# A change to a kernel

A Trainium2 kernel in raw Bass. Each change is traced through the code before it is run; then its result is given, and at the end why.

## The inputs

From the reference program:

~~~python
D_MODEL = 1024
BATCH = 1
SEQ = 1024
DEPTH = 2
N_MIXERS = 2
PLE_DIM = 256
CONV_DIM = D_MODEL
CONV_WIDTH = 31
HEAD_DIM = 64
HEADS_PER_GROUP = 8
DILATION_GROUPS = ((128, 1), (512, 4), (2048, 16))
N_GROUPS = len(DILATION_GROUPS)
QKV_DIM = N_GROUPS * HEADS_PER_GROUP * HEAD_DIM
ATTN_OUT_DIM = HEADS_PER_GROUP * HEAD_DIM
BLOCK = 128
ROPE_THETA = 500000.0
ROT_DIM = HEAD_DIM // 4
EPS = 1e-6
NEG_INF = -1e30
N_CONV_LAYERS = (DEPTH + 1) // 2
N_ATTN_LAYERS = DEPTH // 2
OUT_SCALE = (2.0 * DEPTH) ** -0.5
PLE_SCALE = 0.5
DEPTH_2 = 1
GRID_W = 64
NA_HEADS = 8
NA_HEAD_DIM = 64
NA_WIDTH = NA_HEADS * NA_HEAD_DIM
NA_ROWS = 8
NA_COLS = 16
RET_HEADS = 4
RET_QK_DIM = 64
RET_V_DIM = 2 * RET_QK_DIM
RET_QK_WIDTH = RET_HEADS * RET_QK_DIM
RET_V_WIDTH = RET_HEADS * RET_V_DIM
RET_CHUNK = 128
ROPE_BASE = 10000.0
MIX_WIDTH = NA_WIDTH + RET_V_WIDTH
IN_WIDTH = 3 * NA_WIDTH + 2 * RET_QK_WIDTH + 2 * RET_V_WIDTH
D_FF = 4 * D_MODEL
NEG = -1e30
F32 = jnp.float32
def setup_inputs(seed=0):
    out = dict(first_inputs(seed))
    for name, value in second_inputs(seed + 1).items():
        if name != "x":
            out[name + "_2"] = value
    return out
def setup_inputs(seed=0):
    import zlib
    import numpy as np
    out = dict(_drawn_inputs(seed))
    spreads = {}
    factors = {'norm_g': 8.0,
     'conv_dw_b': 6.37,
     'conv_ln_g': 8.0,
     'conv_ln_b': 8.0,
     'attn_q_norm': 8.0,
     'attn_k_norm': 8.0,
     'ple_norm_g': 64.0,
     'na_rpb_2': 200.0,
     'ret_norm_gain_2': 51.17,
     'norm_mix_2': 10.303,
     'norm_mlp_2': 51.744,
     'norm_final_2': 19.182}
    for name, (base, spread) in spreads.items():
        noise = np.random.default_rng([zlib.crc32(name.encode()), seed]).standard_normal(out[name].shape)
        drawn = base * np.exp(spread * noise) if base else spread * noise
        out[name] = __import__('jax').numpy.asarray(drawn.astype(out[name].dtype))
    for name, factor in factors.items():
        out[name] = (out[name] * factor).astype(out[name].dtype)
    return out
~~~

## The kernel

This version passes the check below. Parts that the changes do not touch are left out, as marked.

~~~python
from collections import defaultdict
from contextlib import ExitStack, contextmanager
import concourse.bass as bass
from concourse import mybir
F32 = mybir.dt.float32
F32R = mybir.dt.float32r
I32 = mybir.dt.int32
ALU = mybir.AluOpType
ACT = mybir.ActivationFunctionType
AX = mybir.AxisListType
P = 128
D = 1024
T = 1024
KT = D // P
HALF = 512
PLE_K = 2
CONV_W = 31
PAD = CONV_W - 1
HD = 64
ROT_HALF = HD // 8
PAIRS = 4
GROUPS = 3
BLOCKS = T // P
GRID_W = 64
NA_ROWS = 8
RET_HEADS = 4
# ... lines 27 to 29 left out
SCALE = HD**-0.5
# ... lines 31 to 33 left out
RPB_COLS = 2 * 16 - 1
RPB_ROW = RPB_COLS * GRID_W
RPB_HEAD = (2 * NA_ROWS - 1) * RPB_ROW
TWO_PI_PARTS = (6.28125, 0.0019350051879882812, 3.0199157663446e-07)
POOL_TAPS = 10
# ... lines 39 to 52 left out
NA_KEYS = [(0, 4, False), (0, 4, False), (0, 5, True), (1, 5, True), (2, 5, True), (3, 5, True),
           (4, 4, False), (4, 4, False)]
NA_ALL = 14
NA_INNER = 10
# ... lines 57 to 62 left out
        self.cd = 0
        self.ab = 0
    def now(self, name, back=0):
        at = self.base[name] - back
        for i, per in self.loops:
            at = i * per.get(name, 0) + at
        return at
    def next(self, name, n=1):
        self.base[name] += n
        return self.now(name)
# ... lines 73 to 83 left out
class Region:
    def __init__(self, nc, *spans):
        self.nc, self.spans = nc, [list(s) for s in spans]
    def take(self, name, shape, dt=F32):
        n = 4
        for x in shape[1:]:
            n *= x
        for span in self.spans:
            if span[1] - span[0] >= n:
                at = span[0]
                span[0] += -(-n // 32) * 32
                self.at = at
                return self.nc.alloc_sbuf_tensor_at(name, shape, dt, offset=at)
        raise ValueError(f"no room for {name}")
def build(nc, x, p, positions, vecs, dw, w, wp, rpb, decay, masks, na_masks, rot, mats, diffs, stats_dram, out):
    with ExitStack() as ctx:
# ... lines 100 to 103 left out
        S = Semaphores()
        base = -(-nc.sbuf_base // 64) * 64
        end = nc.sbuf_usable_end
        KB = 1024
# ... lines 108 to 113 left out
        HB = split_pair("HB", HB0, KT)
# ... lines 115 to 121 left out
        ones = rm.take("ones", [P, P])
# ... lines 123 to 125 left out
        eps = rm.take("eps", [P, 1])
# ... lines 127 to 132 left out
        def col(name, k=0, n=1):
            return vec[:, VEC[name] + k:VEC[name] + k + n]
        def dcol(name, k):
            return vec[:, bass.ds(k + VEC[name], 1)]
# ... lines 137 to 172 left out
        YS = split_pair("YS", HB0 + 32 * KB, PAIRS)
        rmix = Region(nc, (HA0, HB0), (free0, end))
        mix = rmix.take("mix", [P, KT, T])
        nqT, nkT, nvT = (rmix.take(n, [P, T]) for n in ("nqT", "nkT", "nvT"))
        nV = rmix.take("nV", [P, BLOCKS, P])
        na_mask = rmix.take("na_mask", [P, NA_ALL + NA_INNER, GRID_W])
        bias = [rmix.take(f"bias{h}", [P, NA_ALL + NA_INNER, GRID_W]) for h in range(2)]
        nO = rmix.take("nO", [P, BLOCKS, 2, HD])
        NK = 5 * P
        nsc = [rmix.take(f"nsc{i}", [P, NK]) for i in range(2)]
        npt = [rmix.take(f"npt{i}", [P, NK]) for i in range(2)]
# ... lines 184 to 199 stand in the diff
        OC = T - HD
        block = ctx.enter_context(nc.Block())
        UNITS = [(h, b) for h in range(2) for b in range(BLOCKS)]
        def attn_keys(g, b):
            own = (b, 1, P if g < 2 else 2 * P)
            if (g == 0 and b > 0) or (g == 1 and b % 2):
# ... lines 206 to 223 left out
        def _(sp):
            n = Tally()
            def weight_pair(t):
                for q in range(2):
                    sp.wait_ge(S[f"w_ready{q}"], n.now(f"w_ready{q}"))
# ... lines 229 to 233 left out
            sp.dma_start(ones[:, :], mats[0]).then_inc(S["ones_loaded"], 16)
# ... lines 235 to 238 left out
            sp.dma_start(ident[:, :], mats[1]).then_inc(S["ident_loaded"], 16)
            sp.dma_start(head_ones[:, :], mats[2]).then_inc(S["head_ones_loaded"], 16)
            sp.dma_start(perm[:, :], mats[3]).then_inc(S["perm_loaded"], 16)
# ... lines 242 to 249 left out
        def _(pool):
            n = Tally()
            def settle():
                pool.sem_inc(S["pool_settled"], 1)
# ... lines 254 to 309 left out
        def _(pe):
            n = Tally()
            def take_ab():
                b = n.ab
                n.ab ^= 1
                pe.wait_ge(S[f"ab_free{b}"], n.now(f"ab_free{b}"))
                n.next(f"ab_free{b}")
                return b
            def take_cd():
                b = n.cd
                n.cd ^= 1
                pe.wait_ge(S[f"cd_free{b}"], n.now(f"cd_free{b}"))
                n.next(f"cd_free{b}")
                return b
            def products(b, q, h, ks, w0=0, first=True, last=True):
                hi, lo = h
                for k in ks:
                    for step, (wt, act) in enumerate(((w_hi[q], hi), (w_hi[q], lo), (w_lo[q], hi))):
                        for c in range(2):
                            cols = slice(c * HALF, (c + 1) * HALF)
                            op = pe.matmul(AB[b][:, cols], wt[:, w0 + k, :], act[:, k, cols],
                                           start=(first and k == ks[0] and step == 0),
                                           stop=(last and k == ks[-1] and step == 2))
                return op
            def linear(q, h, pre=None):
                pe.wait_ge(S[f"w_ready{q}"], n.next(f"w_ready{q}"))
                b = take_ab()
                for k in range(KT):
                    if pre:
                        pre(k)
                    op = products(b, q, h, [k], first=(k == 0), last=(k == KT - 1))
                op.then_inc(S[f"lin_done{q}"], 1)
                return b
            def column_sums(src, m, b, first=True, last=True, ps=CD):
                for c in range(2):
                    cols = slice(c * HALF, (c + 1) * HALF)
                    op = pe.matmul(ps[b][:, cols], m[:, :], src[:, cols], start=first, stop=last)
                return op
# ... lines 348 to 403 left out
            def turn(src, count):
                b = take_cd()
                for c in range(count):
                    op = pe.transpose(CD[b][:, c * P:(c + 1) * P], src(c), ident[:, :])
                return b, op
# ... lines 409 to 447 left out
            def dilated(g, q):
# ... lines 449 to 452 left out
                for u in range(BLOCKS + 2):
# ... lines 454 to 475 left out
                    if u >= 2:
                        k0, nk, _ = attn_keys(g, u - 2)
                        pe.wait_ge(S["turned_copied"], n.next("turned_copied"))
                        for h in range(2):
                            for c in range(nk):
                                at = (h * nk + c) * P
# ... lines 482 to 495 left out
            def kv(q):
                linear_around(q ^ 1, KT // 2, lambda: head_squares("q"))
                linear_around(q, 3, lambda: head_squares("k"))
            def combine():
                pe.wait_ge(S["O_scaled"], n.next("O_scaled"))
                b = take_cd()
                for c in range(2):
# ... lines 503 to 508 left out
                    for i, (g, blk, dst, sel) in enumerate(todo):
                        op = pe.matmul(dst, O[:, g, blk, :], sel, start=(i == 0), stop=(i == len(todo) - 1),
                                       skip_group_check=True)
# ... lines 512 to 549 left out
            opening(0, HB)
            with n.loop(pe, PAIRS // 2, w_ready0=3, w_ready1=3, ab_free0=3, ab_free1=3, cd_free0=18, cd_free1=18,
                        scores_out=32, probs_ready=32, turned_copied=32, nO_scaled=2):
                def turn_out():
                    pe.wait_ge(S["nO_scaled"], n.next("nO_scaled"))
                    turn(lambda c: nO[:, c, :, :].rearrange("p h d -> p (h d)"), BLOCKS)[1] \
                        .then_inc(S["combined"], 1)
                for t in range(2):
                    linear(t ^ 1, HB)
                    if t == 1:
                        turn_out()
# ... lines 561 to 619 stand in the diff
            def down():
                def u_ready(k):
                    pe.wait_ge(S["u_ready"], n.next("u_ready"))
                linear(0, HB, pre=u_ready)
                for t in range(1, KT):
                    linear(t % 2, HB)
            opening(0, HA)
            for t in range(1, KT):
                linear(t % 2, HA)
            down()
            with n.loop(pe, FF_CHUNKS - 1, w_ready0=8, w_ready1=8, ab_free0=8, ab_free1=8, u_ready=KT):
# ... lines 631 to 635 left out
        def _(act):
            n = Tally()
            def settle():
                if n.loops:
                    act.sem_inc(S["act_settled"], 1)
            def after(name):
                act.wait_ge(S[name], n.next(name))
            def pass_ab(count=1):
                for _ in range(count):
                    n.next(f"ab_free{n.ab}")
                    n.ab ^= 1
            def after_ab():
                b = n.ab
                n.ab ^= 1
                act.wait_ge(S[f"ab_free{b}"], n.next(f"ab_free{b}"))
            def next_cd():
                b = n.cd
                n.cd ^= 1
                n.next(f"cd_free{b}")
                return b, S[f"cd_free{b}"]
            def next_ab():
                b = n.ab
                n.ab ^= 1
                n.next(f"ab_free{b}")
                return b, S[f"ab_free{b}"]
            def inverse_root(dst, b, scale, done, ps=CD, free="cd_free"):
                act.activation(dst, ps[b][:, :], ACT.Ln, scale=scale, bias=eps[:, :]).then_inc(S[f"{free}{b}"], 1)
                act.wait_ge(S[f"{free}{b}"], n.now(f"{free}{b}"))
                act.activation(dst, dst, ACT.Exp, scale=-0.5).then_inc(S[done], 1)
            def norm_stats():
                after("stats_done")
                b, _ = next_cd()
                inverse_root(rstd[:, :], b, 1.0 / D, "rstd_ready")
            def absorb(gain, hi, xs):
                settle()
                act.activation(hi, xs, ACT.Identity, scale=gain).then_inc(S["hi_ready"], 1)
# ... lines 672 to 692 left out
            def tap_products(u, c, part):
# ... lines 694 to 700 left out
                for j in range(TAP_ENDS[part], TAP_ENDS[part + 1]):
                    at = CONV_W - POOL_TAPS + j
# ... lines 703 to 705 left out
                    act.activation(tap_out[j % 2][:, :], ypad[u][:, at:at + T], ACT.Identity,
                                   scale=act_dw[:, at:at + 1]).then_inc(S["tap_product"], 1)
# ... lines 708 to 845 left out
            def roots(between=None):
                for name, src, root, dst in (("q", q_in, q_root, qT), ("k", k_in, k_root, kT)):
# ... lines 848 to 857 left out
                    b, _ = next_cd()
# ... lines 859 to 862 left out
            def pair(j, last):
# ... lines 864 to 869 left out
                for g in range(GROUPS):
# ... lines 871 to 875 left out
                    for src, dst in stats_moves(st[:, g], g, g):
                        act.dma_start(dst, src).then_inc(S["stats_stored"], 16)
# ... lines 878 to 883 left out
                act.activation(cw[:, 0, :], cw[:, 0, :], ACT.Exp).then_inc(S["share_ready"], 1)
# ... lines 885 to 888 left out
            with n.loop(act, PAIRS - 1, ab_free0=5, ab_free1=5, cd_free0=17, cd_free1=17, q_sum=3, k_sum=3,
                        q_gained=3, k_gained=3, scores_out=24,
                        v_turned=3, turned=24, unit_done=24, probs_ready=24, stats_stored=80, stats_seen=240,
# ... lines 892 to 895 left out
            act.wait_ge(S[f"cd_free{b}"], n.now(f"cd_free{b}"))
            for k in range(PAIRS):
                act.copy(YS[0][:, k, :], y_at[:, k, :]).then_inc(S["ys_hi"], 1)
# ... lines 899 to 902 left out
            def load_bias(pair):
                for h in range(2):
                    for d0, count, at in ((1, NA_ALL, 0), (3, NA_INNER, NA_ALL)):
                        for par in (1, 0):
                            row = (pair * 2 + h) * RPB_HEAD + ((d0 - par) * RPB_ROW + RPB_COLS // 2)
                            src = bass.AP(tensor=rpb.tensor, offset=row,
# ... lines 909 to 913 left out
            with n.loop(act, PAIRS // 2, ab_free0=3, ab_free1=3, cd_free0=18, cd_free1=18, scores_out=32, v_turned=2,
                        turned=32, unit_done=32, combined=2) as i:
                for t in range(2):
# ... lines 917 to 919 left out
                    pass_ab(3)
                    attention(lambda bq: NA_KEYS[bq][:2], nsc, npt, nV,
                              lambda h, bq, w: nst[:, h, w, bq:bq + 1])
                    if t == 0:
                        load_bias(pair + 1)
                    after("combined")
                    b, free = next_cd()
# ... lines 927 to 995 stand in the diff
            norm_stats()
            def up():
                for t in range(KT):
                    after_ab()
                    act.wait_ge(S["u_ready"], n.now("u_ready"))
                    n.next("u_ready")
                    act.activation(sq[:, :], ta[:, :], ACT.Square).then_inc(S["u_sq"], 1)
                    act.wait_ge(S["u_sq"], n.next("u_sq"))
                    act.copy(HB[0][:, t, :], sq[:, :]).then_inc(S["u_hi"], 1)
            with n.loop(act, FF_CHUNKS - 1, ab_free0=8, ab_free1=8, u_sq=KT, u_ready=KT):
                up()
                pass_ab(KT)
            up()
            act.wait_ge(S["u_ready"], n.now("u_ready"))
            for k in range(KT):
# ... lines 1011 to 1013 left out
                act.activation((sq, ta)[k % 2][:, :], X[:, k, :], ACT.Square).then_inc(S["sq_ready"], 1)
# ... lines 1015 to 1020 left out
        def _(dve):
            n = Tally()
            def after(name, count=1):
                dve.wait_ge(S[name], n.next(name, count))
            def next_ab():
                b = n.ab
                n.ab ^= 1
                n.next(f"ab_free{b}")
                return b, S[f"ab_free{b}"]
            def next_cd():
                b = n.cd
                n.cd ^= 1
                n.next(f"cd_free{b}")
                return b, S[f"cd_free{b}"]
            def settle():
                if n.loops:
                    dve.sem_inc(S["dve_settled"], 1)
            def step(op):
                op.then_inc(S["dve_step"], 1)
                dve.wait_ge(S["dve_step"], n.next("dve_step"))
            def absorb(gain, h, k, xs):
                after("hi_ready")
                dve.scalar_tensor_tensor(h[1][:, k, :], xs, gain, h[0][:, k, :].bitcast(F32), ALU.mult,
                                         ALU.subtract).then_inc(S["h_ready"], 1)
                after("sq_ready")
                dve.wait_ge(S["ssum_added"], n.now("ssum_added"))
# ... lines 1047 to 1064 left out
            def evacuate(dst, q, ps=None):
                after(f"lin_done{q}")
                b, free = next_ab()
                dve.tensor_tensor(dst, AB[b][:, :] if ps is None else ps(AB[b]),
                                  rstd[:, :] if ps is None else ps(rstd), ALU.mult).then_inc(free, 1)
                return b
# ... lines 1071 to 1233 left out
                dve.tensor_tensor(src[:, :], src[:, :], cosT[:, :], ALU.mult).then_inc(S["dve_step"], 1)
# ... lines 1235 to 1268 left out
            def pair(j, last):
# ... lines 1270 to 1304 left out
                dve.tensor_tensor(y_at[:, j, :], CD[b][:, :], y_at[:, j, :], ALU.mult).then_inc(free, 1)
                dve.wait_ge(free, n.now(f"cd_free{b}"))
# ... lines 1307 to 1309 left out
            with n.loop(dve, PAIRS - 1, ab_free0=5, ab_free1=5, cd_free0=17, cd_free1=17, lin_done0=5, lin_done1=5,
                        q_swapped=192, k_swapped=192, q_root_ready=3, k_root_ready=3, dve_step=34, scores_done=24,
                        turned=24, unit_done=24, stats_seen=240, share_ready=1, gate_silu=1, combined=1) as j:
                pair(j, last=False)
            pair(PAIRS - 1, last=True)
            for k in range(PAIRS):
                dve.wait_ge(S["ys_hi"], k + 1)
                dve.tensor_tensor(YS[1][:, k, :], y_at[:, k, :], YS[0][:, k, :].bitcast(F32),
                                  ALU.subtract).then_inc(S["ys_ready"], 1)
# ... lines 1319 to 1324 left out
            with n.loop(dve, PAIRS // 2, ab_free0=3, ab_free1=3, cd_free0=18, cd_free1=18, lin_done0=3, lin_done1=3,
                        bias_loaded=256, dve_step=6, scores_done=32, turned=32, unit_done=32):
                for t in range(2):
# ... lines 1328 to 1333 left out
                    def bias_of(h, bq):
                        k0, nk, inner = NA_KEYS[bq]
                        r0 = NA_ALL if inner else 2 * (k0 - bq) + 6
                        return bias[h][:, r0:r0 + 2 * nk, :].rearrange("p r c -> p (r c)")
                    attention(lambda bq: NA_KEYS[bq][:2], nsc, bias_of, lambda h, bq: nO[:, bq, h, :],
                              lambda h, bq, w: nst[:, h, w, bq:bq + 1])
                    for b in range(2):
                        dve.wait_ge(S[f"cd_free{b}"], n.now(f"cd_free{b}"))
                    step(dve.reciprocal(nst[:, :, 1, :], nst[:, :, 1, :]))
                    scale = nst[:, :, 1, :].rearrange("p h b -> p b h").unsqueeze(3)
                    dve.tensor_tensor(nO[:, :, :, :], nO[:, :, :, :], scale.to_broadcast([P, BLOCKS, 2, HD]),
                                      ALU.mult).then_inc(S["nO_scaled"], 1)
                    next_cd()
# ... lines 1347 to 1426 stand in the diff
            def up():
                for t in range(KT):
                    after(f"lin_done{t % 2}")
                    b, free = next_ab()
                    dve.scalar_tensor_tensor(ta[:, :], AB[b][:, :], 0.0, rstd[:, :], ALU.max,
                                             ALU.mult).then_inc(free, 1)
                    after("u_hi")
                    dve.tensor_tensor(HB[1][:, t, :], sq[:, :], HB[0][:, t, :].bitcast(F32),
                                      ALU.subtract).then_inc(S["u_ready"], 1)
            def down(t):
                after(f"lin_done{t % 2}")
                b, free = next_ab()
                dve.tensor_tensor(X[:, t, :], X[:, t, :], AB[b][:, :], ALU.add).then_inc(free, 1)
# ... lines 1440 to 1445 left out
            for t in range(KT + 1):
                if t < KT:
                    down(t)
                if t >= 1:
                    after("sq_ready")
                    dve.wait_ge(S["ssum_added"], n.now("ssum_added"))
                    dve.tensor_tensor(ssum[:, :], ssum[:, :], (sq, ta)[(t - 1) % 2][:, :],
                                      ALU.add).then_inc(S["ssum_added"], 1)
# ... lines 1454 to 1456 left out
            for k in DVE_OUT:
                dve.scalar_tensor_tensor(X[:, k, :], X[:, k, :], col("final", k), rstd[:, :], ALU.mult,
                                         ALU.mult).then_inc(S["out_ready"], 1)
def _tables():
# ... lines 1461 to 1467 left out
    row, c = i // GRID_W, i % GRID_W
    first = np.clip(c - 8, 0, GRID_W - 16)
    k = np.arange(GRID_W)
    seen = (k[None, :] >= first[:, None]) & (k[None, :] < first[:, None] + 16)
    rows = np.arange(-4, 6)
# ... lines 1473 to 1475 left out
    na_masks = np.where(np.concatenate([every, inner], axis=1), 0, NEG).astype(f32)
    inv = 1.0 / (f32(10000.0) ** (np.arange(0, HD, 2, dtype=f32) / f32(HD)))
    ang = (inv.astype(f32)[i % HD % (HD // 2)][:, None] * np.arange(T, dtype=f32)[None, :]).astype(f32)
    rot = np.stack([np.cos(ang.astype(np.float64)), np.sin(ang.astype(np.float64))]).astype(f32)
    def swap(half):
        m = np.zeros((P, P), f32)
        for o in range(P):
            d = o % HD
            if d < half:
                m[o + half, o] = -1.0
            elif d < 2 * half:
# ... lines 1487 to 1495 stand in the diff
    return masks, na_masks, rot, mats, diffs, inv_freq
def _layout(a):
    import numpy as np
    def tiles(m):
        kk, mm = m.shape
        return np.ascontiguousarray(m.reshape(kk // P, P, mm // P, P).transpose(2, 1, 0, 3))
    masks, na_masks, rot, mats, diffs, inv_freq = _tables()
    ci, ai, wi = tiles(a["conv_w_in"][0]), tiles(a["attn_w_in"][0]), tiles(a["w_in_2"][0])
# ... lines 1504 to 1506 left out
    ao = ao.reshape(4, 2, P, 4, P).transpose(0, 2, 1, 3, 4).reshape(4, P, KT, P)
    w = []
    for c in range(KT):
        w += [ci[c], ci[KT + c]] + ([ci[2 * KT + c - 1]] if c else [])
    w += [ci[3 * KT - 1]]
    w += list(tiles(a["conv_w_out"][0])) + list(ple[0])
    for j in range(PAIRS):
        w += [ai[k * 12 + g * 4 + j] for g in range(GROUPS) for k in range(3)] + [ai[36 + j]]
# ... lines 1515 to 1523 stand in the diff
    w = np.stack(w).reshape(N_W, P, KT * P)
    def cols(v):
        return v.reshape(-1, P).T
    vecs = np.concatenate(
        [cols(v) for v in (a["norm_g"][0], a["ple_norm_g"][0], a["norm_g"][1], a["ple_norm_g"][1], a["norm_mix_2"][0],
# ... lines 1529 to 1535 stand in the diff
        "positions": a["positions"],
        "vecs": vecs,
        "dw": a["conv_dw"][0].reshape(CONV_W, KT, P).transpose(2, 1, 0),
# ... lines 1539 to 1545 stand in the diff
def kernel(**inputs):
    import numpy as np
    from concourse import bacc
    from concourse.bass_utils import run_bass_kernel_spmd
    arrays = _layout({k: np.asarray(v) for k, v in inputs.items()})
    nc = bacc.Bacc("TRN2", target_bir_lowering=False, num_devices=1)
    args = {k: nc.dram_tensor(k + "_dram", v.shape, mybir.dt.from_np(v.dtype), kind="ExternalInput").ap()
# ... lines 1553 to 1558 left out
~~~

## The check

Each version is built for the chip and then run in the instruction-level simulator with its race detector on. The run must end, and the outputs must be finite and agree with the reference within bounds. A version can fail by a data race, a semaphore race, a deadlock, NaN or inf, wrong values, a read of memory that it has not written, or a refusal by the build. The simulator fills memory that was never written with NaN and refuses most reads of bytes that still belong to an earlier tile.

## Change 1, to the kernel above

~~~diff
--- before.py
+++ after.py
@@ -184,16 +184,32 @@
         nst = rmix.take("nst", [P, 2, 2, BLOCKS])
         rqT = nqT
         rr = Region(nc, (HA0 + 36 * KB, HB0), (free0, end))
-        rkT, rtmp, rcos, rsin = (rr.take(n, [P, T]) for n in ("rkT", "rtmp", "rcos", "rsin"))
-        rV = rr.take("rV", [P, BLOCKS, P])
-        SPAN = T + (BLOCKS - 1) * P
-        decay_t = rr.take("decay_t", [P, SPAN])
-        sd = rr.take("sd", [P, 2, T])
-        d_neg = Region(nc, (rr.at, rr.at + 8 * KB)).take("d_neg", [P, SPAN])
-        lg = rr.take("lg", [P, 2, RET_HEADS])
-        r_root, r_m1 = (rr.take(n, [P, T]) for n in ("r_root", "r_m1"))
-        def lg_col(way, head):
-            return lg[:, way, bass.ds(head, 1)]
+        rkT, qs = (rr.take(n, [P, T]) for n in ("rkT", "qs"))
+        rV = [rr.take(f"rV{h}", [P, BLOCKS, P]) for h in range(2)]
+        r_m1, KZ, sd, sd_sq = [], [], [], []
+        for h in range(2):
+            KZ.append(rr.take(f"KZ{h}", [P, BLOCKS, P]))
+            r_m1.append(Region(nc, (rr.at, rr.at + 4 * KB)).take(f"r_m1{h}", [P, T]))
+        for h in range(2):
+            sd.append(rr.take(f"sd{h}", [P, BLOCKS, P]))
+            sd_sq.append(Region(nc, (rr.at, rr.at + 4 * KB)).take(f"sd_sq{h}", [P, T]))
+        in_sd = Region(nc, (rr.at, rr.at + 4 * KB))
+        steps = in_sd.take("steps", [P, 2 * P + 2])
+        d_neg = in_sd.take("d_neg", [P, P])
+        rcos = rr.take("rcos", [P, T])
+        St = [Region(nc, (rr.at, rr.at + 4 * KB)).take("St0", [P, BLOCKS, P])]
+        rsin = rr.take("rsin", [P, T])
+        St.append(Region(nc, (rr.at, rr.at + 4 * KB)).take("St1", [P, BLOCKS, P]))
+        tab = rr.take("tab", [P, 2 * RET_HEADS * P + 3 * RET_HEADS])
+        TAB_X, TAB_Z = RET_HEADS * P, 2 * RET_HEADS * P
+        centre = rr.take("centre", [P, P])
+        lg = rr.take("lg", [P, 4, RET_HEADS])
+        def lg_col(row, head):
+            return lg[:, row, head:head + 1]
+        def by_chunk(t):
+            return t[:, :].rearrange("p (c i) -> p c i", c=BLOCKS)
+        def every_chunk(at):
+            return tab[:, at:at + P].unsqueeze(1).to_broadcast([P, BLOCKS, P])
         p_a, p_b = side("A", HA0), side("B", HB0)
         AB = [ctx.enter_context(nc.psum_tensor(f"ps_{n}", [P, T], F32)) for n in "AB"]
         CD = [ctx.enter_context(nc.psum_tensor(f"ps_{n}", [P, T], F32)) for n in "CD"]
@@ -561,59 +577,93 @@
                     linear(t, HB)
                     neighbourhood(t ^ 1)
                 turn_out()
+            def evacuated(b):
+                pe.wait_ge(S[f"ab_free{b}"], n.now(f"ab_free{b}"))
+            def chunk(t, c, rows=slice(0, P)):
+                return t[rows, c * P:(c + 1) * P]
+            def centred_turn(v):
+                b = take_cd()
+                for c in range(BLOCKS):
+                    op = pe.matmul(chunk(CD[b], c), chunk(v, c), centre[:, :], start=True, stop=True)
+                op.then_inc(S["v_turned"], 1)
+            def chunk_states(h):
+                b = take_cd()
+                for c in range(BLOCKS):
+                    op = pe.matmul(chunk(CD[b], c), KZ[h][:, c, :], rV[h][:, c, :], start=True, stop=True)
+                op.then_inc(S["kv_done"], 1)
+            def head_outs():
+                ob = [CD[take_cd()], CD[take_cd()]]
+                for h in range(2):
+                    for c in range(BLOCKS):
+                        pe.matmul(chunk(ob[h], c), rV[h][:, c, :], sd[h][:, c, :], start=(c % 4 == 0), stop=False,
+                                  skip_group_check=True)
+                pe.wait_ge(S["xi_ready"], n.next("xi_ready", 2))
+                pe.wait_ge(S["state_ready"], n.next("state_ready", 2))
+                fwd, bwd = slice(0, HD), slice(HD, P)
+                for q, hf, hb in ((rqT, 0, 1), (qs, 1, 0)):
+                    for c in range(BLOCKS):
+                        if c > 0:
+                            op = pe.matmul(chunk(ob[hf], c), St[hf][fwd, c, :], chunk(q, c, fwd), start=False,
+                                           stop=(hf == 1 and c % 4 == 3), skip_group_check=True)
+                        if c < BLOCKS - 1:
+                            op = pe.matmul(chunk(ob[hb], c), St[hb][bwd, c, :], chunk(q, c, bwd), start=False,
+                                           stop=(hb == 0 and c in (3, 6)), skip_group_check=True)
+                op.then_inc(S["out_done"], 1)
+            def head_vars():
+                for h in range(2):
+                    pe.wait_ge(S["r_sq_ready"], n.next("r_sq_ready"))
+                    column_sums(sd_sq[h], ones, take_cd()).then_inc(S["r_var"], 1)
+            def mix_part(b, q, ks):
+                for k in ks:
+                    pe.wait_ge(S["mix_ready"], k + 1)
+                    op = products(b, q, HB, [k], first=(k == 0), last=(k == KT - 1))
+                return op
+            pe.wait_ge(S["centre_loaded"], 16)
             for i in range(RET_HEADS // 2):
-                def evacuated(b):
-                    pe.wait_ge(S[f"ab_free{b}"], n.now(f"ab_free{b}"))
+                last = i == RET_HEADS // 2 - 1
+                v_in = [mix[:, PAIRS + 2 * i + h, :] for h in range(2)]
                 bk = linear(1, HB)
                 evacuated(bk ^ 1)
                 column_sums(rqT, perm, take_cd()).then_inc(S["rq_swapped"], 1)
+                bv = linear(0, HB)
                 evacuated(bk)
                 column_sums(rkT, perm, take_cd()).then_inc(S["rk_swapped"], 1)
-                bv = linear(0, HB)
                 linear(1, HB)
                 evacuated(bv)
-                turned, op = turn(lambda c: rtmp[:, c * P:(c + 1) * P], BLOCKS)
-                op.then_inc(S["v_turned"], 1)
-                v_copied = n.now(f"cd_free{turned}")
-                pe.wait_ge(S["rqk_ready"], n.next("rqk_ready"))
-                for h in range(2):
-                    rows = slice(HD * h, HD * h + HD)
-                    slots = []
-                    for jt in range(BLOCKS + 1):
-                        if jt < BLOCKS:
-                            b = take_ab()
-                            slots.append(b)
-                            for c in range(2):
-                                cols = slice(c * HALF, (c + 1) * HALF)
-                                op = pe.matmul(AB[b][:, cols], rkT[rows, jt * P:(jt + 1) * P], rqT[rows, cols],
-                                               start=True, stop=True)
-                            op.then_inc(S["rs_done"], 1)
-                        if jt == 1:
-                            pe.wait_ge(S[f"cd_free{turned}"], v_copied)
-                            out_b = take_cd()
-                        if jt >= 1:
-                            evacuated(slots[jt - 1])
-                            for c in range(2):
-                                cols = slice(c * HALF, (c + 1) * HALF)
-                                op = pe.matmul(CD[out_b][:, cols], rV[:, jt - 1, :], sd[:, (jt - 1) % 2, cols],
-                                               start=(jt == 1), stop=(jt == BLOCKS))
-                            op.then_inc(S["sd_used"], 1)
-                    if h == 0 or i == 0:
-                        bv = linear(0, HB)
-                    pe.wait_ge(S[f"cd_free{out_b}"], n.now(f"cd_free{out_b}"))
-                    column_sums(r_m1, ones, take_cd()).then_inc(S["r_sum"], 1)
-                    if h == 0:
-                        linear(1, HB)
-                        evacuated(bv)
-                        turned, op = turn(lambda c: rtmp[:, c * P:(c + 1) * P], BLOCKS)
-                        op.then_inc(S["v_turned"], 1)
-                        v_copied = n.now(f"cd_free{turned}")
-                    pe.wait_ge(S["r_sq_ready"], n.next("r_sq_ready"))
-                    column_sums(r_root, ones, take_cd()).then_inc(S["r_var"], 1)
-            def mix_ready(k):
-                pe.wait_ge(S["mix_ready"], k + 1)
-            linear(0, HB, pre=mix_ready)
-            linear(1, HB)
+                centred_turn(v_in[0])
+                pe.wait_ge(S["rk_ready"], n.next("rk_ready"))
+                turn(lambda c: chunk(rkT, c), BLOCKS)[1].then_inc(S["k_turned"], 1)
+                bg = linear(0, HB)
+                evacuated(bg ^ 1)
+                centred_turn(v_in[1])
+                pe.wait_ge(S["rq_ready"], n.next("rq_ready"))
+                sb = [AB[take_ab()], CD[take_cd()]]
+                for c in range(BLOCKS):
+                    for h in range(2):
+                        rows = slice(HD * h, HD * h + HD)
+                        op = pe.matmul(chunk(sb[h], c), chunk(rkT, c, rows), chunk(rqT, c, rows), start=True, stop=True)
+                op.then_inc(S["rs_done"], 1)
+                chunk_states(0)
+                pe.wait_ge(S["w_ready1"], n.next("w_ready1"))
+                bg = take_ab()
+                op = products(bg, 1, HB, range(PAIRS), last=False)
+                if last:
+                    op.then_inc(S["h_half_used"], 1)
+                chunk_states(1)
+                products(bg, 1, HB, range(PAIRS, KT), first=False).then_inc(S["lin_done1"], 1)
+                head_outs()
+                if not last:
+                    linear(0, HB)
+                    head_vars()
+            pe.wait_ge(S["w_ready0"], n.next("w_ready0"))
+            m0 = take_ab()
+            mix_part(m0, 0, range(KT - 2))
+            head_vars()
+            pe.wait_ge(S["w_ready1"], n.next("w_ready1"))
+            m1 = take_ab()
+            mix_part(m1, 1, range(KT - 2))
+            mix_part(m0, 0, range(KT - 2, KT)).then_inc(S["lin_done0"], 1)
+            mix_part(m1, 1, range(KT - 2, KT)).then_inc(S["lin_done1"], 1)
             with n.loop(pe, KT // 2 - 1, w_ready0=1, w_ready1=1, ab_free0=1, ab_free1=1):
                 for t in range(2):
                     linear(t, HB)
@@ -927,69 +977,82 @@
                     settle()
                     act.copy(mix[:, pair, :], CD[b][:, :]).then_inc(free, 1)
             act.wait_ge(free, n.now(f"cd_free{b}"))
-            act.dma_start(rcos[:, :], rot[0]).then_inc(S["rcos_loaded"], 16)
-            act.dma_start(rsin[:, :], rot[1]).then_inc(S["rsin_loaded"], 16)
             act.dma_start(lg[:, :, :], decay).then_inc(S["decay_loaded"], 16)
+            act.dma_start(steps[:, :], diffs).then_inc(S["diffs_loaded"], 16)
+            def load_rot():
+                act.dma_start(rcos[:, :], rot[0]).then_inc(S["rot_loaded"], 16)
+                act.dma_start(rsin[:, :], rot[1]).then_inc(S["rot_loaded"], 16)
+            load_rot()
+            act.dma_start(centre[:, :], mats[4]).then_inc(S["centre_loaded"], 16)
             act.wait_ge(S["decay_loaded"], 16)
             act.activation(lg[:, :, :], lg[:, :, :], ACT.Exp).then_inc(S["gamma_ready"], 1)
             act.wait_ge(S["gamma_ready"], 1)
             act.activation(lg[:, :, :], lg[:, :, :], ACT.Ln, scale=-1.0, bias=1.0).then_inc(S["gamma_ready"], 1)
-            act.wait_ge(S["gamma_ready"], 2)
+            after("decay_arg")
+            act.activation(tab[:, :], tab[:, :], ACT.Exp).then_inc(S["tab_ready"], 1)
+            act.wait_ge(S["tab_ready"], 1)
             def round_mix(ks):
                 for k in ks:
                     act.copy(HB[0][:, k, :], mix[:, k, :]).then_inc(S["mix_hi"], 1)
             for i in range(RET_HEADS // 2):
-                def load_diffs():
-                    act.dma_start(decay_t[:, :], diffs).then_inc(S["diffs_loaded"], 16)
+                last = i == RET_HEADS // 2 - 1
                 def gate(h):
-                    pass_ab()
                     after_ab()
                     g = mix[:, i * 2 + h + PAIRS, :]
-                    settle()
                     act.activation(g, g, ACT.Silu).then_inc(S["gate_silu"], 1)
-                def decay_table():
-                    after("decay_arg")
-                    act.activation(decay_t[:, :], decay_t[:, :], ACT.Exp).then_inc(S["decay_ready"], 1)
-                def values_turned():
+                def values_turned(h):
                     after("v_turned")
                     b, free = next_cd()
-                    act.copy(rV[:, :, :].rearrange("p b d -> p (b d)"), CD[b][:, :]).then_inc(free, 1)
-                def head_out():
-                    pass_ab(BLOCKS)
-                    act.wait_ge(S["sd_used"], n.next("sd_used", BLOCKS))
+                    act.copy(rV[h][:, :, :].rearrange("p c e -> p (c e)"), CD[b][:, :]).then_inc(free, 1)
+                def keys_turned():
+                    after("k_turned")
                     b, free = next_cd()
-                    act.activation(r_m1[:, :], CD[b][:, :], ACT.Identity, scale=SCALE).then_inc(free, 1)
-                def squares():
-                    b, free = next_cd()
-                    act.wait_ge(free, n.now(f"cd_free{b}"))
-                    act.activation(r_root[:, :], r_m1[:, :], ACT.Square).then_inc(S["r_sq_ready"], 1)
-                def head_root():
-                    after("r_var")
-                    b, _ = next_cd()
-                    inverse_root(r_root[:, :], b, 1.0 / P, "r_root_ready")
-                pass_ab(1 if i == 0 else 2)
+                    k = CD[b][:, :].rearrange("p (c h d) -> p c h d", c=BLOCKS, h=2)
+                    for h in range(2):
+                        for way in range(2):
+                            at = TAB_Z + way * RET_HEADS + 2 * i + h
+                            op = act.activation(KZ[h][:, :, way * HD:(way + 1) * HD], k[:, :, h, :], ACT.Identity,
+                                                scale=tab[:, at:at + 1])
+                    op.then_inc(free, 1)
+                pass_ab(3)
                 next_cd()
                 next_cd()
-                load_diffs()
+                after("rq_ready")
+                for h in range(2):
+                    act.dma_start(qs[HD * h:HD * h + HD, :], rqT[HD * (1 - h):HD * (1 - h) + HD, :]) \
+                        .then_inc(S["qs_loaded"], 16)
+                values_turned(0)
+                keys_turned()
+                values_turned(1)
                 gate(0)
-                decay_table()
-                values_turned()
-                head_out()
-                load_diffs()
-                decay_table()
-                squares()
+                pass_ab()
+                if last:
+                    act.wait_ge(S["h_half_used"], 1)
+                    round_mix(range(PAIRS))
                 gate(1)
-                values_turned()
-                head_root()
-                head_out()
-                last = i == RET_HEADS // 2 - 1
                 if last:
-                    round_mix(range(0, 2))
-                squares()
-                if last:
-                    round_mix(range(2, PAIRS))
-                head_root()
-            for k in range(PAIRS, KT):
+                    act.wait_ge(S["r_out"], 2)
+                    round_mix(range(PAIRS, KT - 2))
+                else:
+                    pass_ab()
+                for _ in range(3):
+                    next_cd()
+                after("out_done")
+                if not last:
+                    load_rot()
+                for h in range(2):
+                    b, free = next_cd()
+                    act.activation(sd_sq[h][:, :], CD[b][:, :], ACT.Square, scale=SCALE).then_inc(S["r_sq_ready"], 1)
+                    act.activation(r_m1[h][:, :], CD[b][:, :], ACT.Identity, scale=SCALE).then_inc(free, 1)
+                after("r_var")
+                after("r_var")
+                var = [next_cd() for _ in range(2)]
+                for h, (b, free) in enumerate(var):
+                    act.activation(sd_sq[h][:, :], CD[b][:, :], ACT.Ln, scale=1.0 / P, bias=eps[:, :]).then_inc(free, 1)
+                for h, (b, free) in enumerate(var):
+                    act.wait_ge(free, n.now(f"cd_free{b}"))
+                    act.activation(sd_sq[h][:, :], sd_sq[h][:, :], ACT.Exp, scale=-0.5).then_inc(S["r_root_ready"], 1)
+            for k in range(KT - 2, KT):
                 act.wait_ge(S["r_out"], k - PAIRS + 1)
                 round_mix([k])
             absorb_sum("mlp", HA)
@@ -1347,80 +1410,109 @@
                     evacuate(nqT[:, :], t ^ 1)
             for b in range(2):
                 dve.wait_ge(S[f"cd_free{b}"], n.now(f"cd_free{b}"))
-            for name in ("rcos_loaded", "rsin_loaded"):
-                dve.wait_ge(S[name], 16)
-            dve.wait_ge(S["gamma_ready"], 2)
             def mix_rest(ks):
                 for k in ks:
                     dve.wait_ge(S["mix_hi"], k + 1)
                     dve.tensor_tensor(HB[1][:, k, :], mix[:, k, :], HB[0][:, k, :].bitcast(F32),
                                       ALU.subtract).then_inc(S["mix_ready"], 1)
+            def decay_args():
+                after("gamma_ready", 2)
+                after("diffs_loaded", 16)
+                apart, toward = steps[:, 0:P], steps[:, P:2 * P]
+                for head in range(RET_HEADS):
+                    d = tab[:, head * P:(head + 1) * P]
+                    dve.tensor_scalar(d, apart, 0.0, lg_col(0, head), ALU.max, ALU.mult).then_inc(S["dve_step"], 1)
+                    n.next("dve_step")
+                    step(dve.tensor_scalar(d_neg[:, :], apart, 0.0, lg_col(1, head), ALU.min, ALU.mult))
+                    step(dve.tensor_tensor(d, d, d_neg[:, :], ALU.subtract))
+                    dve.tensor_scalar(tab[:, TAB_X + head * P:TAB_X + (head + 1) * P], toward, lg_col(3, head), None,
+                                      ALU.mult)
+                for way in range(2):
+                    at = TAB_Z + way * RET_HEADS
+                    dve.tensor_scalar(tab[:, at:at + RET_HEADS], lg[:, way, :], steps[:, 2 * P + way:2 * P + way + 1],
+                                      None, ALU.mult)
+                at = TAB_Z + 2 * RET_HEADS
+                dve.tensor_scalar(tab[:, at:at + RET_HEADS], lg[:, 2, :], float(P), None,
+                                  ALU.mult).then_inc(S["decay_arg"], 1)
             for i in range(RET_HEADS // 2):
-                if i:
-                    evacuate(rqT[:, :], 0)
-                evacuate(rkT[:, :], 1)
-                for name, t in (("rq_swapped", rqT), ("rk_swapped", rkT)):
+                last = i == RET_HEADS // 2 - 1
+                def turned_pair(name, t, other, ready):
                     after(name)
+                    if name == "rq_swapped":
+                        after("rot_loaded", 32)
                     step(dve.tensor_tensor(t[:, :], t[:, :], rcos[:, :], ALU.mult))
                     b, free = next_cd()
-                    dve.tensor_tensor(r_m1[:, :], CD[b][:, :], rsin[:, :], ALU.mult).then_inc(free, 1)
+                    dve.tensor_tensor(other[:, :], CD[b][:, :], rsin[:, :], ALU.mult).then_inc(free, 1)
                     dve.wait_ge(free, n.now(f"cd_free{b}"))
-                    op = dve.tensor_tensor(t[:, :], t[:, :], r_m1[:, :], ALU.add)
-                    if t is rqT:
-                        step(op)
-                op.then_inc(S["rqk_ready"], 1)
-                def decay_args(h):
-                    head = i * 2 + h
-                    after("diffs_loaded", 16)
-                    step(dve.tensor_scalar(d_neg[:, :], decay_t[:, :], 0.0, lg_col(1, head), ALU.min, ALU.mult))
-                    step(dve.tensor_scalar(decay_t[:, :], decay_t[:, :], 0.0, lg_col(0, head), ALU.max, ALU.mult))
-                    dve.tensor_tensor(decay_t[:, :], decay_t[:, :], d_neg[:, :], ALU.subtract) \
-                        .then_inc(S["decay_arg"], 1)
-                def less_mean():
-                    after("r_sum")
+                    dve.tensor_tensor(t[:, :], t[:, :], other[:, :], ALU.add).then_inc(S[ready], 1)
+                def states(h):
+                    after("kv_done")
                     b, free = next_cd()
-                    dve.scalar_tensor_tensor(r_m1[:, :], CD[b][:, :], -1.0 / P, r_m1[:, :], ALU.mult,
-                                             ALU.add).then_inc(free, 1)
+                    kv = by_chunk(CD[b])
+                    fwd, bwd = slice(0, HD), slice(HD, P)
+                    at = TAB_Z + 2 * RET_HEADS + 2 * i + h
+                    end_c = BLOCKS - 1
+                    for c in range(end_c):
+                        for way, src, dst in ((fwd, c, c + 1), (bwd, end_c - c, end_c - c - 1)):
+                            if c == 0:
+                                op = dve.tensor_copy(St[h][way, dst, :], kv[way, src, :])
+                            else:
+                                dve.wait_ge(S["dve_step"], n.now("dve_step", 1))
+                                op = dve.scalar_tensor_tensor(St[h][way, dst, :], St[h][way, src, :],
+                                                              tab[way, at:at + 1], kv[way, src, :], ALU.mult, ALU.add)
+                            if c < end_c - 1:
+                                op.then_inc(S["dve_step"], 1)
+                                n.next("dve_step")
+                            elif way == fwd:
+                                op.then_inc(S["state_ready"], 1)
+                            else:
+                                op.then_inc(free, 1)
                 def finish(h):
                     after("r_root_ready")
-                    step(dve.tensor_tensor(r_m1[:, :], r_m1[:, :], r_root[:, :], ALU.mult))
+                    step(dve.tensor_tensor(r_m1[h][:, :], r_m1[h][:, :], sd_sq[h][:, :], ALU.mult))
                     after("gate_silu")
                     gate = mix[:, i * 2 + h + PAIRS, :]
-                    dve.scalar_tensor_tensor(gate, r_m1[:, :], dcol("ret_gain", i * 2 + h), gate, ALU.mult,
+                    dve.scalar_tensor_tensor(gate, r_m1[h][:, :], col("ret_gain", i * 2 + h), gate, ALU.mult,
                                              ALU.mult).then_inc(S["r_out"], 1)
                     dve.wait_ge(S["r_out"], n.next("r_out"))
-                def decayed(h):
-                    after("decay_ready")
-                    for jt in range(BLOCKS):
-                        after("rs_done")
-                        if jt >= 2:
-                            after("sd_used")
-                        b, free = next_ab()
-                        at = (BLOCKS - 1 - jt) * P
-                        dve.tensor_tensor(sd[:, jt % 2, :], AB[b][:, :], decay_t[:, at:at + T],
-                                          ALU.mult).then_inc(free, 1)
-                        if h == 1 and jt == 3:
-                            finish(0)
-                    after("sd_used", 2)
+                evacuate(rkT[:, :], 1)
+                if i == 0:
+                    decay_args()
+                turned_pair("rq_swapped", rqT, qs, "rq_ready")
+                evacuate(mix[:, i * 2 + PAIRS, :], 0)
+                turned_pair("rk_swapped", rkT, r_m1[0], "rk_ready")
+                evacuate(mix[:, i * 2 + 1 + PAIRS, :], 1)
+                for _ in range(3):
                     next_cd()
-                decay_args(0)
-                evacuate(rtmp[:, :], 0)
-                evacuate(mix[:, i * 2 + PAIRS, :], 1)
-                next_cd()
-                decayed(0)
-                decay_args(1)
-                evacuate(rtmp[:, :], 0)
-                less_mean()
+                evacuate(mix[:, i * 2 + PAIRS, :], 0)
+                if i == 0:
+                    after("tab_ready")
+                after("rs_done")
+                ab, ab_free = next_ab()
+                cd, cd_free = next_cd()
+                dve.tensor_tensor(sd[1][:, :, :], by_chunk(CD[cd]), every_chunk((2 * i + 1) * P),
+                                  ALU.mult).then_inc(cd_free, 1)
+                dve.tensor_tensor(sd[0][:, :, :], by_chunk(AB[ab]), every_chunk(2 * i * P),
+                                  ALU.mult).then_inc(ab_free, 1)
+                after("qs_loaded", 32)
+                for t, x_at in ((rqT, 0), (qs, P)):
+                    dve.tensor_tensor(by_chunk(t), by_chunk(t), every_chunk(TAB_X + 2 * i * P + x_at),
+                                      ALU.mult).then_inc(S["xi_ready"], 1)
+                states(0)
+                if last:
+                    mix_rest(range(PAIRS))
+                states(1)
                 evacuate(mix[:, i * 2 + 1 + PAIRS, :], 1)
-                next_cd()
-                next_cd()
-                decayed(1)
-                less_mean()
-                next_cd()
-                if i == RET_HEADS // 2 - 1:
-                    mix_rest(range(PAIRS))
-                finish(1)
-            mix_rest(range(PAIRS, KT))
+                if last:
+                    mix_rest(range(PAIRS, KT - 2))
+                for _ in range(4):
+                    next_cd()
+                if not last:
+                    after("out_done")
+                    evacuate(rqT[:, :], 0)
+                for h in range(2):
+                    finish(h)
+            mix_rest(range(KT - 2, KT))
             absorb_sum("mlp", HA)
             next_cd()
             after("rstd_ready")
@@ -1487,9 +1579,9 @@
                 m[o - half, o] = 1.0
         return m
     heads = (i[:, None] // HD == i[None, :] // HD).astype(f32)
-    mats = np.stack([np.ones((P, P), f32), np.eye(P, dtype=f32), heads, swap(HD // 2)])
-    span = T + (BLOCKS - 1) * P
-    diffs = (np.arange(span)[None, :] - (BLOCKS - 1) * P - i[:, None]).astype(f32)
+    mats = np.stack([np.ones((P, P), f32), np.eye(P, dtype=f32), heads, swap(HD // 2), np.eye(P, dtype=f32) - f32(1.0 / P)])
+    toward = np.where(i[:, None] < HD, i[None, :] + 1, P - i[None, :])
+    diffs = np.concatenate([i[None, :] - i[:, None], toward, (P - 1 - i)[:, None], i[:, None]], axis=1).astype(f32)
     rope_inv = 1.0 / (f32(500000.0) ** (np.arange(0, 16, 2, dtype=f32) / f32(16)))
     sign = np.where(i % HD < ROT_HALF, -1, 1)
     inv_freq = np.where(i % HD < 2 * ROT_HALF, sign * rope_inv.astype(f32)[i % ROT_HALF], 0).astype(f32)
@@ -1515,9 +1607,7 @@
     w += list(ao) + list(ple[1])
     w += [wi[k * 4 + j] for j in range(PAIRS) for k in range(3)]
     for j in range(2):
-        w += [wi[12 + j], wi[14 + j]]
-        for h in (2 * j, 2 * j + 1):
-            w += [wi[16 + h], wi[20 + h]]
+        w += [wi[12 + j], wi[14 + j]] + [wi[at + h] for at in (16, 20) for h in (2 * j, 2 * j + 1)]
     w += list(tiles(a["w_out_2"][0]))
     for c in range(FF_CHUNKS):
         w += list(up[c * KT:(c + 1) * KT]) + list(tiles(down[c * D:(c + 1) * D]))
@@ -1529,7 +1619,10 @@
                            a["norm_mlp_2"][0], a["norm_final_2"], a["conv_dw_b"][0], a["conv_ln_g"][0],
                            a["conv_ln_b"][0], a["ret_norm_gain_2"][0], np.tile(a["attn_q_norm"][0], 2),
                            np.tile(a["attn_k_norm"][0], 2), inv_freq)], axis=1)
-    decay = np.stack([a["ret_decay_fwd_2"][0], a["ret_decay_bwd_2"][0]])
+    fwd, bwd = (np.broadcast_to(a[f"ret_decay_{way}_2"][0], (P, RET_HEADS)) for way in ("fwd", "bwd"))
+    low = np.arange(P)[:, None] < HD
+    decay = np.stack([fwd, bwd, np.where(low, fwd, bwd),
+                      np.where(low, fwd, bwd.reshape(P, 2, 2)[:, :, ::-1].reshape(P, RET_HEADS))], axis=1)
     out = {
         "x": a["x"][0].T.reshape(KT, P, T),
         "p": a["p"][:, 0].transpose(0, 2, 1).reshape(2, PLE_K, P, T),
@@ -1539,7 +1632,7 @@
         "w": w,
         "wp": a["ple_w_proj"].reshape(2, PLE_K, P, KT, P).transpose(0, 3, 2, 1, 4),
         "rpb": np.tile(a["na_rpb_2"][0], (1, 1, GRID_W)),
-        "decay": np.broadcast_to(decay, (P, 2, RET_HEADS)),
+        "decay": decay,
         "masks": masks, "na_masks": na_masks, "rot": rot, "mats": mats, "diffs": diffs,
     }
     return {k: np.ascontiguousarray(v) for k, v in out.items()}
~~~

### Trace

1. The diff, hunk by hunk.
 - Allocation: rtmp, decay_t and r_root go. rV, KZ/r_m1, sd/sd_sq and St become pairs. r_m1 shares KZ, sd_sq shares sd, steps/d_neg share sd1, and St0/St1 share rcos/rsin. tab and centre are new, and lg grows.
 - PE: centred turn, key turn, chunk states, chunked scores, head outputs, variances, split mix products. New semaphores are kv_done, xi_ready, state_ready, out_done, h_half_used and others.
 - ACT: table load, KZ scaling, qs DMA, square and root stages.
 - DVE: decay_args, turned_pair, states, finish, mix_rest.
 - Host: diffs, mats[4], weight order, decay [P,4,4].

2. CD alternation per head pair. PE takes 12: rq swap, rk swap, v0, k, v1, score, kv0, kv1, two outputs, two variances. ACT steps 2+3+3+2+2 = 12. DVE steps 2+3+1+2+4 = 12. AB after rq: PE takes rk, v0, v1, g0, score, g1, then rq or m0. ACT has pass_ab(3), after_ab, pass_ab, after_ab, then one more if not last. DVE has four evacuations, next_ab, g1, then rq. All three agree.

3. Weight order is q, k, v0, v1, g0, g1 on slots 0,1,0,1,0,1. PE uses 1 for k, then 0,1,0,1, then `linear(0, HB)` for the next q. The DVE evacuation slots match.

4. Does the gate overwrite v in mix too early? Gate 0 waits for its lin_done0, which PE issues after centred_turn(v0). Gate 1's lin_done1 follows centred_turn(v1). The Trainium skill states that matmuls complete in program order, so these close.

5. Shared bytes.
 - rcos/rsin: DVE writes St after its rotations, and `load_rot()` follows `after("out_done")`. The second rotation waits for 64.
 - KZ0 is written after k_turned, which follows rk_ready, so DVE is done with r_m1[0]. ACT rewrites r_m1 after out_done.
 - steps/d_neg: sd[1] is written after tab_ready, which follows decay_arg.
 - sd_sq is written after out_done, and Ln overwrites it after two r_var.
 - qs: ACT waits rq_ready before the DMA, and DVE waits for 32 before scaling. Two DMAs with a wait for their full sum is sound.

6. Space. If HA spans 64 KiB, rr has 28672 bytes there: rkT, qs, two rV, two KZ and sd0 fill it exactly. The free span then holds 12288+4160+512+64 = 17024 bytes, against 6144+10240+128 = 16512 for rmix. That is 512 bytes more. The lines fixing free0 are left out, so this total cannot be finished.

7. Accumulation in head_outs. Chunks 0-3 are one bank and 4-7 the next. `start=(c % 4 == 0)` clears the bits, and chunks 1-3 overwrite where they are clear. Later matmuls use start=False and add. Row halves 0-63 and 64-127 go to different tensors at each c. At the change of q, the last writes were bank 1 and the next are bank 0. Stops fall at c=3,7 for ob[1] and c=3,6 for ob[0], the last write of each bank.

8. Arithmetic. Forward distance is (i+1)+(P-1-j) and backward is (P-i)+j. Row 3 of decay swaps the pair for the upper half: rqT upper rows are head 2i+1, and qs upper rows are head 2i. The reversed bwd gives exactly those. Centring v before the linear mixing equals subtracting the output mean. Values agree.

9. Progress near the end. ACT waits `h_half_used`, which PE increments after half of g1 without needing DVE's states. DVE then gets mix_hi for 0..3. PE's chunk_states(1) needs only the sd[1] release. Outputs 4 and 5 need r_out 2 from the first pair, and 6 and 7 need the head_vars that precede them on PE. No cycle. HB k=4,5 is overwritten after gate(1) sees g1 evacuated.

10. PE's inputs for head_outs. ob take 9 waits for kv0's release by the last bwd op, take 10 for kv1's. The fwd ends come by state_ready 2 and the scaled queries by xi_ready 2. These close for PE.

11. Is each step of the recurrence in states ordered behind its predecessor? end_c = 7, and s is dve_step at entry.
 - c=0: the fwd copy increments to s+1 and the bwd copy to s+2.
 - c=1: fwd waits now-1 = s+1, which is fwd c0, and increments to s+3. bwd waits s+2, which is bwd c0, and increments to s+4.
 - c=3: fwd waits s+5, bwd waits s+6, each its own predecessor.
 - c=5: fwd increments to s+11, writing St[fwd,6]. bwd increments to s+12: src=2, dst=1, writing St[bwd,1].
 - c=6: `if c < end_c - 1` is false. fwd waits s+11, its predecessor, and increments state_ready. `n.next("dve_step")` is not run.
 - c=6, bwd: the tally is still s+12, so `n.now("dve_step", 1)` is again s+11. It reads St[bwd,1], written by bwd c5, whose increment is s+12.
 The wait is one short.

12. Does anything else order bwd c5 before bwd c6? Between them stands only fwd c6, with its wait for s+11 and an increment of state_ready that DVE never waits on. No other engine feeds back. The Trainium skill says the DRAIN does not make a same-engine read-after-write safe and that a semaphore is needed. It also reports that one intervening DVE op removed the stale read on silicon, so the value may be right. The ordering is still missing for a race detector that follows semaphores. It occurs in all four states calls.

13. Is same-engine ordering kept elsewhere? decay_args uses step() before each dependent read, turned_pair waits free, and finish uses step(). The xi multiply reads rqT after qs_loaded, which follows rq_ready. The code thus waits for each DVE read-after-write except the one in step 11.

14. Weighing. Counts, overlays, PSUM groups and decay algebra close. The one printed fault is certain on every schedule: bwd c=6 reads St[h][64:128, 1, :] with a wait satisfied before its writer signals. It should first be met in the first pair, states(0), as a data race on SBUF. The remaining doubts are whether the detector accepts the intervening instruction, and the unseen space limit. The forecast is a data race.

Verdict before the run: it fails with a data race (chance of passing: 17 in 100).

### Result

The version failed with a data race.

~~~text
RaceCondition: Single-core race (core 0)
READ(St0_137) without proper synchronization with prior op WRITE(St0_137) which is DVE instruction #1355, but this READ is only synchronized with DVE instructions through #1354.
Prior Instruction I-11918 : DVE TensorScalarPtr wait:S[dve_step]>=190 out=[dt.float32@St0_137_set+65664:[[1024, 64], [1, 128]]] in=[dt.float32@St0_137_set+65792:[[1024, 64], [1, 128]], dt.float32@tab_140_set+67336:[[1036, 64], [1, 1]], dt.float32@ps_D_set+65792:[[1024, 64], [1, 128]]] op0=AluOpType.mult reverse0=False op1=AluOpType.add reverse1=False apply_transpose=False is_tensor_scalar_addr=False is_scalar_tensor_tensor=True is_tensor_tensor_scan=False negate_second_output=False  update:S[dve_step]++1
Current Instruction I-11922 : DVE TensorScalarPtr wait:S[dve_step]>=191 out=[dt.float32@St0_137_set+65536:[[1024, 64], [1, 128]]] in=[dt.float32@St0_137_set+65664:[[1024, 64], [1, 128]], dt.float32@tab_140_set+67336:[[1036, 64], [1, 1]], dt.float32@ps_D_set+65664:[[1024, 64], [1, 128]]] op0=AluOpType.mult reverse0=False op1=AluOpType.add reverse1=False apply_transpose=False is_tensor_scalar_addr=False is_scalar_tensor_tensor=True is_tensor_tensor_scan=False negate_second_output=False  update:S[cd_free1]++1
~~~

## Trying a fix

Step 11 found this fault. I-11922 is the backward c=6 update of St0: it reads offset 65664 after waiting for 191, while its writer I-11918, backward c=5 and DVE instruction #1355, brings dve_step to 192. The last backward update must therefore wait for the undiminished tally.

~~~diff
--- before.py
+++ after.py
@@ -1458,5 +1458,6 @@
                                 op = dve.tensor_copy(St[h][way, dst, :], kv[way, src, :])
                             else:
-                                dve.wait_ge(S["dve_step"], n.now("dve_step", 1))
+                                back = 0 if c == end_c - 1 and way == bwd else 1
+                                dve.wait_ge(S["dve_step"], n.now("dve_step", back))
                                 op = dve.scalar_tensor_tensor(St[h][way, dst, :], St[h][way, src, :],
                                                               tab[way, at:at + 1], kv[way, src, :], ALU.mult, ALU.add)
~~~

Only the backward c=6 wait rises, from s+11 to s+12, in all four calls of states. Its writer already supplies that increment earlier on DVE, so no deadlock or changed total follows. Forward c=6 and the earlier waits keep their right values. The remaining risk is a second fault behind the first, in the overlays of the second pair, the final mix products or the left-out weight loads; the printed orders for the first two close. Chance of passing: 80 in 100.

The patched version failed with a data race.

~~~text
PsumBankConflict: PSUM bank conflict (core 0): PE WRITE(ps_D) and the earlier PE WRITE(ps_D) both use PSUM bank 6, partitions 0-31, and nothing orders them: the earlier instruction is PE instruction #7292 and engine PE is only synchronized with PE instructions through #7246. PSUM collision: two Tensor Engine matmuls from different row tiles (stationary operands at SBUF partitions 0 and 64, tiling mode 64x128) write the same PSUM bank quadrant (partitions 0-127 and 0-127) without ordering. The PE array runs different row tiles of one tiling mode concurrently; on trn2 this is NRT error 1004 (PSUM_COLLISION) at 4 or more fp32 columns per matmul and silently wrong sums at 1-2 columns. Order the two with a semaphore wait, or put them on different banks. (neuron-cc's scheduler fences such pairs, in a pass concourse does not run; Tile serializes the accesses to each PSUM bank.)
[cut]
~~~

### A second try, on top of the first

The first fault is gone, and a second that it hid now shows in head_outs. States(0) released its ps_D through cd_free1, so ob[0], two takes later, is ps_D again. The rqT pass writes it from St[0][fwd], whose rows start at partition 0; the qs pass writes it from St[0][bwd], at partition 64. Bank 6 holds chunks 0 to 3, so qs c=0 meets the rqT writes of c=1 to 3. Nothing makes PE wait between the passes: the earlier write is #7292, PE is synchronized only through #7246. The change's loop over q brought this; step 7 saw only has-written bits. Banks of ob[1] swap from partition 64 to 0 likewise. One wait between the passes, on the last rqT matmul, covers all four banks; inside a pass each tensor keeps one row tile.

~~~diff
--- before.py
+++ after.py
@@ -609,4 +609,7 @@
                             op = pe.matmul(chunk(ob[hb], c), St[hb][bwd, c, :], chunk(q, c, bwd), start=False,
                                            stop=(hb == 0 and c in (3, 6)), skip_group_check=True)
+                    if q is rqT:
+                        op.then_inc(S["row_tiles_done"], 1)
+                        pe.wait_ge(S["row_tiles_done"], n.next("row_tiles_done"))
                 op.then_inc(S["out_done"], 1)
             def head_vars():
~~~

The last rqT matmul is forward c=7. Matmuls complete in order, so its increment covers the whole pass, and PE waits on work that it has already issued: no deadlock. The tally rises once per head pair, outside any hardware loop, and out_done still follows the last qs matmul. Scores keep one row tile per tensor. Risks are that a new semaphore is created on first use, which is likely, and a later hidden fault in the output stage or second pair. Chance of passing: 77 in 100.

The patched version passed the check.

The pass confirms both waits for the check: 192 for the last backward update, and one between the passes of `head_outs`; the patched version was not run on a chip. The patch cures both faults for the check. No run tried the second wait without the first. Try 2's "step 7 saw only has-written bits" is false: step 7 also noted "Row halves 0-63 and 64-127 go to different tensors at each c" and the bank change.

## Why change 1 failed

The first rule comes from the message and the Trainium skill's VectorE page: a same-engine read-after-write on VectorE needs a wait or an explicit drain. Before the change this recurrence in `states` was not there, and in the printed lines each dependent DVE op waited for its writer, directly or through another engine.

On the chip this pair is likely safe. That page measured that one intervening DVE op removes the stale read, and forward c=6 intervenes. By its model, an instruction whose start quadrant changes is held until earlier ones finish, and the chains alternate between partitions 0 and 64. Chip behaviour is not run.

The second rule is the second message's, and the Trainium skill's PSUM page has it too: TensorE writes from different row tiles of one tiling mode into one bank and quadrant need ordering, because such row tiles can run concurrently. Before the change, `take_ab` waited for the slot's release between scores of different row halves. Here eight matmuls stand between the nearest such writes to the named bank, so a collision on the chip is unlikely.

On a chip. Only the checker objects to this; by the code and the pages no harm to the result on a chip follows (not run).

The trace in hindsight. Step 11 decided the first fault, and it holds. Step 14's doubt, whether an intervening op satisfies the detector, is settled: it does not. Step 6's space limit is settled too, since the version was built and ran in the simulator, though that step rested on left-out lines. Step 14's "should first be met in the first pair", in states(0), is confirmed: the scalar operand's offset 67336 is 64*1036 + 1032, which is `TAB_Z + 2 * RET_HEADS + 2 * i + h` with i=0 and h=0. Its "The one printed fault" is false, as the second run shows. Its claim that the PSUM groups close holds for the start flags but leaves out the order of the row tiles. Step 7 saw the row halves and the bank change at the change of q, but did not ask what orders writes from two row tiles into one bank across the passes. Step 10 never names how PE gets `sd[0]`: its wait is indirect, through a later DVE release of kv0. The patched version keeps that and passed, so the detector accepts it. Step 13's claim of no other unwaited DVE read-after-write holds in the printed lines.

To carry over. When interleaved chains on one engine wait a fixed distance back in a shared tally, recount the last trip, where an op signals another semaphore and leaves the tally unmoved. An intervening compute instruction on the same engine does not replace the wait for this checker. When matmuls from different row tiles of one tiling mode accumulate into one PSUM bank, look for a wait between them as well as at the start flags.
